# A change to a kernel

A Trainium2 kernel in Tile. Each change is traced through the code before it is run; then its result is given, and at the end why.

## The inputs

From the reference program:

~~~python
D_MODEL = 1024
BATCH = 1
SEQ = 256
DEPTH = 2
CHUNK = 64
MEM_LEN = 256
HEAD_GROUP = 64
A_WIDTH = 384
B_WIDTH = 320
C_WIDTH = 320
MIX_WIDTH = A_WIDTH + B_WIDTH + C_WIDTH
N_MIX_GROUPS = MIX_WIDTH // HEAD_GROUP
C_GROUPS = C_WIDTH // HEAD_GROUP
A_KERNEL = 31
B_KERNEL = 3
GMLP_BLOCK = 128
PROJ_WIDTH = 2 * A_WIDTH + 3 * B_WIDTH + 2 * C_WIDTH
X_HEADS = 4
X_HEAD_DIM = D_MODEL // X_HEADS
D_FF = 2816
N_EXPERTS = 8
TOP_K = 2
D_EXPERT = 3584
N_DENSE = (DEPTH + 1) // 2
N_MOE = DEPTH // 2
EPS = 1e-6
kernel_name = "hybrid_conv_gmlp_moe_encoder"
_drawn_inputs = setup_inputs
def setup_inputs(seed: int = 0) -> dict:
    key = jax.random.key(seed)
    ks = jax.random.split(key, 32)
    f32 = jnp.float32
    def nrm(k, shape, scale):
        return jax.random.normal(k, shape, f32) * scale
    def gain(k, shape):
        return 1.0 + 0.02 * jax.random.normal(k, shape, f32)
    return {
        "x": nrm(ks[0], (BATCH, SEQ, D_MODEL), 1.0),
        "mem": nrm(ks[1], (BATCH, MEM_LEN, D_MODEL), 1.0),
        "norm_mix_g": gain(ks[2], (DEPTH, D_MODEL)),
        "w_in": nrm(ks[3], (DEPTH, D_MODEL, PROJ_WIDTH), D_MODEL ** -0.5),
        "conv_a_w": nrm(ks[4], (DEPTH, A_KERNEL, A_WIDTH), A_KERNEL ** -0.5),
        "conv_a_b": nrm(ks[5], (DEPTH, A_WIDTH), 0.02),
        "ln_a_g": gain(ks[6], (DEPTH, A_WIDTH)),
        "ln_a_b": nrm(ks[7], (DEPTH, A_WIDTH), 0.02),
        "conv_b_w": nrm(ks[8], (DEPTH, B_KERNEL, B_WIDTH), B_KERNEL ** -0.5),
        "ln_c_g": gain(ks[9], (DEPTH, C_WIDTH)),
        "ln_c_b": nrm(ks[10], (DEPTH, C_WIDTH), 0.02),
        "gmlp_ws": nrm(ks[11], (DEPTH, C_GROUPS, GMLP_BLOCK, GMLP_BLOCK), GMLP_BLOCK ** -0.5),
        "gmlp_b": 1.0 + nrm(ks[12], (DEPTH, C_GROUPS, GMLP_BLOCK), 0.1),
        "mix_out_g": gain(ks[13], (DEPTH, MIX_WIDTH)),
        "w_mix_out": nrm(ks[14], (DEPTH, MIX_WIDTH, D_MODEL), MIX_WIDTH ** -0.5),
        "norm_x_g": gain(ks[15], (DEPTH, D_MODEL)),
        "norm_mem_g": gain(ks[16], (DEPTH, D_MODEL)),
        "w_xq": nrm(ks[17], (DEPTH, D_MODEL, D_MODEL), D_MODEL ** -0.5),
        "w_xkv": nrm(ks[18], (DEPTH, D_MODEL, 2 * D_MODEL), D_MODEL ** -0.5),
        "w_xo": nrm(ks[19], (DEPTH, D_MODEL, D_MODEL), D_MODEL ** -0.5),
        "norm_ffn_g": gain(ks[20], (DEPTH, D_MODEL)),
        "ffn_w_gate": nrm(ks[21], (N_DENSE, D_MODEL, D_FF), D_MODEL ** -0.5),
        "ffn_w_up": nrm(ks[22], (N_DENSE, D_MODEL, D_FF), D_MODEL ** -0.5),
        "ffn_w_down": nrm(ks[23], (N_DENSE, D_FF, D_MODEL), D_FF ** -0.5),
        "moe_router": nrm(ks[24], (N_MOE, D_MODEL, N_EXPERTS), D_MODEL ** -0.5),
        "moe_w_gate": nrm(ks[25], (N_MOE, N_EXPERTS, D_MODEL, D_EXPERT), D_MODEL ** -0.5),
        "moe_w_up": nrm(ks[26], (N_MOE, N_EXPERTS, D_MODEL, D_EXPERT), D_MODEL ** -0.5),
        "moe_w_down": nrm(ks[27], (N_MOE, N_EXPERTS, D_EXPERT, D_MODEL), D_EXPERT ** -0.5),
        "norm_final_g": gain(ks[28], (D_MODEL,)),
    }
def setup_inputs(seed=0):
    import zlib
    import numpy as np
    out = dict(_drawn_inputs(seed))
    spreads = {}
    factors = {'ln_c_g': 3.771,
     'ln_c_b': 3.247,
     'norm_x_g': 8.0,
     'norm_mem_g': 3.846,
     'norm_final_g': 7.483,
     'norm_ffn_g': 3.169}
    for name, (base, spread) in spreads.items():
        noise = np.random.default_rng([zlib.crc32(name.encode()), seed]).standard_normal(out[name].shape)
        drawn = base * np.exp(spread * noise) if base else spread * noise
        out[name] = __import__('jax').numpy.asarray(drawn.astype(out[name].dtype))
    for name, factor in factors.items():
        out[name] = (out[name] * factor).astype(out[name].dtype)
    return out
~~~

## The kernel

This version passes the check below. Parts that the changes do not touch are left out, as marked.

~~~python
import contextlib
import numpy as np
import concourse.bass as bass
from concourse import mybir
F32 = mybir.dt.float32
F32R = mybir.dt.float32r
BF16 = mybir.dt.bfloat16
I32 = mybir.dt.int32
# ... lines 9 to 14 stand in the diff
NT = S // P
KC = D // P
AW, BW, CW = 384, 320, 320
AK, BK = 31, 3
HEADS = 4
FF = 2816
NE = 8
# ... lines 22 to 24 left out
C_MIX, C_X, C_MEM, C_FFN, C_OUT = 0, 8, 16, 24, 32
# ... lines 26 to 29 left out
         "7 b s a k k k 4 m g 23 k k r k 42 k 86 v 31 t 14 v4 66"]
TAPS = [(3, 4, 1), (3, 4, 2)]
SCALE_A = [1, 1]
ATTEND = ["q0 q1 S0 q2 S1 T0 q3 O0 T1 S2 S3 O1.T2.T3.O2.O3.",
# ... lines 34 to 44 stand in the diff
    PE, ACT, DVE, POOL = nc.tensor, nc.scalar, nc.vector, nc.gpsimd
    with contextlib.ExitStack() as c:
        c.enter_context(tc.manual_schedule())
        cp = c.enter_context(tc.tile_pool(name="cp", bufs=1))
        rp = c.enter_context(tc.tile_pool(name="rp", bufs=R_BUFS))
        mp = c.enter_context(tc.tile_pool(name="mp", bufs=M_BUFS))
        hp = c.enter_context(tc.tile_pool(name="hp", bufs=SPLIT_BUFS))
        sp = c.enter_context(tc.tile_pool(name="sp", bufs=SMALL_BUFS))
        pp = c.enter_context(tc.tile_pool(name="pp", bufs=8, space=bass.MemoryType.PSUM))
        n_ = [0]
        def nm(s):
            n_[0] += 1
            return f"{s}{n_[0]}"
        def R(shape, dt=F32, s="r"):
            return rp.tile(shape, dt, name=nm(s), tag="r")
        def M(shape, dt=F32, s="m"):
            return mp.tile(shape, dt, name=nm(s), tag="m")
        def T(shape, dt=F32):
            return sp.tile(shape, dt, name=nm("t"), tag="t")
        def mm(s="mm"):
            return pp.tile([P, 512], F32, name=nm(s), tag="mm")
        h = [cp.tile([P, D], F32, name=f"h{t}") for t in range(NT)]
        ident = cp.tile([P, P], F32, name="ident")
        cct = cp.tile([P, 2 * NCC], F32, name="cct")
        warm = sp.tile([P, 1], F32, name="warm", tag="t")
        nc.gpsimd.memset(warm, 0.0)
        def table(f):
            ACT.activation(warm, warm, f)
        table(AF.Sigmoid)
        xraw = R([P, KC, S], s="xr")
        def load_first():
            nc.sync.dma_start(out=cct, in_=cc)
            for k0, k1 in ((0, 2), (2, 4), (4, 8)):
                nc.sync.dma_start(out=xraw[:, k0:k1], in_=xt_in[:, k0:k1])
        def load_rest():
            nc.sync.dma_start(out=h[0], in_=x[0:P, :])
            nc.sync.dma_start(out=h[1], in_=x[P:S, :])
            nc.sync.dma_start(out=ident, in_=ident_d)
# ... lines 83 to 85 left out
        def pop(n):
            while n and bg:
                q = bg.pop(0)
                q.pop(0)()
                if q:
                    bg.append(q)
                n -= 1
        class Stream:
            def __init__(self, srcs, ahead):
                self.src = srcs
# ... lines 96 to 101 stand in the diff
                    n = len(full)
                    r = R([P, n * w], s="w")
                    if self.nd:
                        nc.sync.dma_start(out=r, in_=a)
# ... lines 106 to 108 left out
                            if then and j == 0:
                                then()
                    self.raw[self.nd] = r
                    self.nd += 1
# ... lines 113 to 134 stand in the diff
            def many(self, n):
                return [self.get(held=j) for j in range(n)]
        def mm3(ps, ah, al, bh, bl, start, stop):
            PE.matmul(ps, ah, bh, start=start, stop=False)
            PE.matmul(ps, ah, bl, start=False, stop=False)
            PE.matmul(ps, al, bh, start=False, stop=stop)
        def tok(t):
            return slice(t * P, (t + 1) * P)
        def rsqrt(v, n):
            y, vh = T([P, n]), T([P, n])
            DVE.tensor_scalar(y.bitcast(I32), v.bitcast(I32), -0.5, RSQRT_SEED, op0=OP.mult, op1=OP.add)
            DVE.tensor_scalar(vh, v, -0.5, None, op0=OP.mult)
            a = T([P, n])
            for _ in range(3):
# ... lines 149 to 159 left out
        class Rms:
            def __init__(self, src):
                self.src = src
                self.nt = len(src)
                self.ss = T([P, self.nt, 2])
            def sq(self, t, n):
                src = self.src[t][:, n * 512:(n + 1) * 512]
                ACT.activation(M([P, 512], BF16, s="jk"), src, AF.Square, accum_out=self.ss[:, t, n:n + 1])
            def r(self):
                v = T([P, self.nt])
                DVE.tensor_tensor(v, self.ss[:, :, 0], self.ss[:, :, 1], op=OP.add)
                DVE.tensor_scalar(v, v, 1.0 / D, EPS, op0=OP.mult, op1=OP.add)
                return rsqrt(v, self.nt)
# ... lines 173 to 180 left out
        def evict_bank(items):
            for hi, lo, ps, g in items:
                ACT.activation(hi, ps, AF.Copy, scale=g)
            for hi, lo, ps, g in items:
                DVE.scalar_tensor_tensor(lo, ps, g, hi.bitcast(F32), op0=OP.mult, op1=OP.subtract)
        class XT:
            def __init__(self, s="xt"):
                self.t = [R([P, 2, 4, S], F32R, s=s) for _ in range(2)]
            def hi(self, k, sl=slice(None)):
                return self.t[k // 4][:, 0, k % 4, sl]
            def lo(self, k, sl=slice(None)):
# ... lines 192 to 200 left out
        class Norm:
            def __init__(self, l, gcol, split=True, more=()):
                self.l, self.g, self.split = l, gcol, split
                self.xt = XT() if split else None
                self.xf = None if split else R([P, KC, S], s="xf")
                self.rms = Rms(h + list(more))
            def T(self, t, k0s=(0, 4)):
                for k0 in k0s:
# ... lines 209 to 212 left out
                    src = [(k0 + j, ps[:, j * P:(j + 1) * P], col(self.l, self.g + k0 + j)) for j in range(4)]
# ... lines 214 to 226 left out
            def load(self, raw, k0, k1):
                ks = range(k0, k1)
                gs = [col(self.l, self.g + k) for k in ks]
                for k, g in zip(ks, gs):
                    ACT.activation(self.xt.hi(k), raw[:, k, :], AF.Copy, scale=g)
                for k, g in zip(ks, gs):
                    DVE.scalar_tensor_tensor(self.xt.lo(k), raw[:, k, :], g, self.xt.hi(k).bitcast(F32),
                                             op0=OP.mult, op1=OP.subtract)
# ... lines 235 to 237 left out
        def proj_cm(st, xt, ps):
            wh, wl = st.get()
# ... lines 240 to 245 left out
        def out_parts(parts, ks, accs, src, first, last, nxt):
            for t in range(NT):
                for n in range(2):
                    w = slice(n * 512, (n + 1) * 512)
                    for i, k in enumerate(ks):
                        a, b = src(k, t)
                        mm3(accs[t][n], a, b, parts[i][0][:, w], parts[i][1][:, w],
                            first and i == 0, last and i == len(ks) - 1)
                    if last:
                        residual(accs, t, n)
                        if t == 1 and n == 0:
                            nxt.T(0)
                        if (t, n) != (1, 1):
                            nxt.rms.sq(t, n)
        def banks():
            return [[mm("acc") for _ in range(2)] for _ in range(NT)]
        def project_out(st, order, src, nxt, hook):
            accs = banks()
            for i, k in enumerate(order[:-3]):
                hook(i)
# ... lines 266 to 272 stand in the diff
                self.m = R([P, NT, D], s="mem")
                nc.sync.dma_start(out=self.m, in_=mem.rearrange("(t p) d -> p t d", p=P))
            def rows(self):
                return [self.m[:, t, :] for t in range(NT)]
            def diag(self, r):
                m = M([P, 3, P], s="dg")
                self.d, self.one = m[:, 0:NT, :], m[:, NT, :]
                nc.gpsimd.memset(self.one, 1.0)
                for t in range(NT):
                    DVE.tensor_scalar(self.d[:, t, :], ident, r[:, t:t + 1], None, op0=OP.mult)
            def spread(self):
                ps = mm()
                for t in range(NT):
                    PE.matmul(ps[:, tok(t)], self.one, self.d[:, t, :], start=True, stop=True)
                ACT.activation(rb, ps[:, 0:S], AF.Copy)
        mr = MemRms()
        class KV:
            def __init__(self, l):
                self.l = l
                self.k = [None, None]
                self.v = [None, None]
                self.nk = 0
                self.nv = 0
                self.kept = {}
# ... lines 297 to 299 left out
            def keep_split(self, c):
                hi, lo = R([P, 2, 1024], F32R, s="khi"), R([P, 2, 1024], F32R, s="klo")
# ... lines 302 to 305 left out
            def load(self):
                self.mt = R([P, KC, S], s="mt")
                nc.sync.dma_start(out=self.mt, in_=mt_in)
# ... lines 309 to 334 left out
            def split_m(self, halves=(0, 1)):
                if halves[0] == 0:
                    self.ms = XT("ms")
                for i in halves:
                    t = self.ms.t[i]
                    src = self.mt[:, 4 * i:4 * i + 4, :]
                    ACT.activation(t[:, 0], src, AF.Copy)
                    DVE.tensor_tensor(t[:, 1], src, t[:, 0].bitcast(F32), op=OP.subtract)
            def v_head(self, st, mid=None):
# ... lines 344 to 348 left out
                parts = st.many(2)
# ... lines 350 to 366 left out
        def token_group(st, xt, nb, width, per, taps, hooks):
            ps = [[mm("z") for _ in range(nb)] for _ in range(NT)]
            for i in range(KC // per):
                wh, wl = st.get()
# ... lines 371 to 381 left out
        def mixer(l, st, kv, norm, start):
# ... lines 383 to 398 left out
            first = start()
# ... lines 400 to 408 left out
            def a_block(i, hooks):
                z = token_group(st, xt, 1, 2 * P, 4, TAPS[l][0], hooks)
                g = M([P, NT, P], s="g")
                sg = M([P, NT, P], s="sg")
# ... lines 413 to 425 left out
            for i in range(3):
                hook = {int(i == 1): todo.pop()} if todo else {0: first} if first else {}
# ... lines 428 to 430 left out
            hook = {0: todo.pop()}
# ... lines 432 to 479 left out
            def group_rms(c0, n, on_act):
# ... lines 481 to 494 left out
                def scale():
# ... lines 496 to 565 left out
            nxt = Norm(l, C_X, more=() if l else mr.rows())
            def hook(i):
                if i == SCALE_A[l]:
                    sc_a()
                if l == 0 and i < 4:
                    nxt.rms.sq(2 + i // 2, i % 2)
                if i == 4:
                    transpose_in(yt, y, l, C_OUT, KORD[5:8])
            project_out(st, KORD, lambda k, t: (yt.hi(k, tok(t)), yt.lo(k, tok(t))), nxt, hook)
            return nxt
        def attention(l, st, kv, norm, nxt):
# ... lines 577 to 591 left out
            def scores(hd):
# ... lines 593 to 599 left out
                src = ps
                if l == 0:
                    src = e
# ... lines 603 to 628 left out
            def values(hd):
# ... lines 630 to 635 left out
                if hd % 2 == 0:
                    o[hd // 2] = R([P, 2, 2, 2, S], F32R, s="o")
# ... lines 638 to 643 left out
            parts = ATTEND[l].split(".")
            def hook(i):
                for w in parts[i].split():
                    if w == "S0" and l == 0:
                        mr.spread()
                    acts[w[0]](int(w[1]))
            project_out(st, list(range(KC)), osrc, nxt, hook)
        later = []
        def pe_later(n=1):
            for _ in range(n):
# ... lines 654 to 660 stand in the diff
            def part(i, wh, wl, t):
                for j in range(per):
                    k = i * per + j
                    w = slice(j * s.w, (j + 1) * s.w)
                    a, b = s.x(k, t)
# ... lines 666 to 672 stand in the diff
                            mid()
# ... lines 674 to 700 stand in the diff
                return s.ah[t][:, fs], s.al[t][:, fs]
# ... lines 702 to 760 stand in the diff
            box = {}
            steps = []
            def first_mid():
                norm.T(1)
                table(AF.Silu)
# ... lines 766 to 772 stand in the diff
                if i == 0:
                    s.mid = first_mid
                s.before = before.get(i)
                if s.last:
# ... lines 777 to 788 stand in the diff
            rt = mct[:, 0:64].rearrange("p (k e) -> p k e", e=NE)
            earlier = mct[:, 64:128].rearrange("p (e f) -> p e f", f=NE)
            ps = mm()
            lp = ps[:, 0:NT * NE].rearrange("p (t e) -> p t e", t=NT)
            def logits(t, ks):
                for k in ks:
                    PE.matmul(lp[:, t, :], norm.xf[:, k, tok(t)], rt[:, k, :], start=k == 0, stop=k == KC - 1)
# ... lines 796 to 801 left out
            logits(0, range(4, KC))
            logits(1, range(KC))
            lg, rank = T([P, NT, NE]), T([P, NT, NE])
# ... lines 805 to 807 left out
            mine = lg.unsqueeze(3).to_broadcast([P, NT, NE, NE])
            DVE.tensor_tensor(a, other, mine, op=OP.is_gt)
            DVE.tensor_tensor(b, other, mine, op=OP.is_equal)
            DVE.tensor_tensor(b, b, earlier.unsqueeze(1).to_broadcast([P, NT, NE, NE]), op=OP.mult)
            DVE.tensor_tensor(a, a, b, op=OP.add)
            DVE.tensor_reduce(rank, a, axis=AX.X, op=OP.add)
            one, two, sel = T([P, NT, NE]), T([P, NT, NE]), T([P, NT, NE])
            selb = T([P, NT, NE], BF16)
            DVE.tensor_scalar(selb, rank, 1.5, None, op0=OP.is_lt)
            DVE.tensor_scalar(sel, rank, 1.5, None, op0=OP.is_lt)
            pc = mm()
            pos = pc[:, 0:NT * NE].rearrange("p (t e) -> p t e", t=NT)
            cnt = pc[:, 32:32 + NE]
            PE.matmul(pos[:, 0, :], tri[:, 0, :], selb[:, 0, :], start=True, stop=True)
            PE.matmul(pos[:, 1, :], tri[:, 1, :], selb[:, 0, :], start=True, stop=False)
            PE.matmul(pos[:, 1, :], tri[:, 0, :], selb[:, 1, :], start=False, stop=True)
            PE.matmul(cnt, tri[:, 1, :], selb[:, 0, :], start=True, stop=False)
# ... lines 825 to 830 stand in the diff
            def weights():
                POOL.tensor_scalar(one, rank, 0.5, None, op0=OP.is_lt)
                POOL.tensor_tensor(two, sel, one, op=OP.subtract)
                POOL.tensor_tensor(a, two, one, op=OP.subtract)
                POOL.tensor_tensor(a, a, lg, op=OP.mult)
                for w in (4, 2):
                    POOL.tensor_tensor(a[:, :, 0:w], a[:, :, 0:w], a[:, :, w:2 * w], op=OP.add)
                POOL.tensor_tensor(dm, a[:, :, 0:1], a[:, :, 1:2], op=OP.add)
                for t in range(NT):
                    ACT.activation(ex[:, t:t + 1], dm[:, t, :], AF.Exp, scale=r[:, t:t + 1])
                table(AF.Silu)
            def combine():
                mxc = T([P, 1])
                DVE.tensor_reduce(mxc, cnt, axis=AX.X, op=OP.max)
                DVE.tensor_copy(nmax, mxc)
                DVE.tensor_scalar(w1, ex, 1.0, None, op0=OP.add)
                DVE.reciprocal(w1, w1)
                DVE.tensor_tensor(w2, w1, ex, op=OP.mult)
                for t in range(NT):
# ... lines 850 to 856 stand in the diff
                nc.sync.dma_start(out=self.g, in_=gfin)
                self.rms = Rms(h)
            def r(self):
                v, y, a, ss = T([P, NT]), T([P, NT]), T([P, NT]), self.rms.ss
                DVE.tensor_tensor(v, ss[:, :, 0], ss[:, :, 1], op=OP.add)
                DVE.tensor_scalar(v, v, 1.0 / D, EPS, op0=OP.mult, op1=OP.add)
                DVE.reciprocal(y, v)
                ACT.activation(y, y, AF.Sqrt)
                DVE.tensor_tensor(a, y, y, op=OP.mult)
                DVE.tensor_tensor(a, a, v, op=OP.mult)
                DVE.tensor_scalar(a, a, -0.5, 1.5, op0=OP.mult, op1=OP.add)
                DVE.tensor_tensor(y, y, a, op=OP.mult)
                return y
            def all(self, part):
                for t, n in ((0, 0), (1, 0), (0, 1), (1, 1)):
                    part(t, n)
                    self.rms.sq(t, n)
                r = self.r()
                for t in range(NT):
                    for n in range(2):
                        w = slice(n * 512, (n + 1) * 512)
                        x = self.x[:, t, w]
# ... lines 879 to 885 stand in the diff
                slot = here
            xg, scat = {}, {}
            fin = Final()
            def save():
                saved.append(R([P, NT, D], s="hs"))
                for t in range(NT):
                    ACT.activation(saved[0][:, t, :], h[t], AF.Copy)
            def gather(e):
# ... lines 894 to 906 stand in the diff
                        kk = slice((k0 + j) * P, (k0 + j + 1) * P)
                        for t in range(NT):
# ... lines 909 to 915 stand in the diff
                    for t in range(NT):
                        PE.transpose(ps[:, tok(t)], box["pg"][:, 1, t, :], ident)
                    scat[e] = M([P, S], F32R, s="sc")
                    ACT.activation(scat[e], ps[:, 0:S], AF.Copy)
                return [one_hot, lambda: block(0), lambda: block(4), back]
            def finish(e):
                y = []
                def half(n, acc):
                    if not n:
                        y.append(R([P, 2, D], F32R, s="y"))
                    w = slice(n * 512, (n + 1) * 512)
                    evict_hl(y[0][:, 0, w], y[0][:, 1, w], acc)
                def part(t, n):
                    ps = mm()
                    w = slice(n * 512, (n + 1) * 512)
                    sc = scat[e][:, tok(t)]
                    PE.matmul(ps, sc, y[0][:, 0, w], start=True, stop=False)
                    PE.matmul(ps, sc, y[0][:, 1, w], start=False, stop=True)
                    DVE.scalar_tensor_tensor(h[t][:, w], ps, comb[:, t, e:e + 1], h[t][:, w],
                                             op0=OP.mult, op1=OP.add)
                def done():
                    if e == NE - 1:
                        fin.all(part)
                        return
                    later.append(lambda: None)
                    for n in range(2):
                        for t in range(NT):
                            later.append(lambda t=t, n=n: part(t, n))
                return half, done
            def prepare(e):
# ... lines 946 to 951 stand in the diff
                later.append(most)
            for i, f in enumerate(first):
                f()
                if i == 0:
                    for _ in range(presplit):
# ... lines 957 to 984 stand in the diff
        def group(l):
            return seq(wa[l], 2, 1024) + seq(wb[l], 2, 3 * BW) + seq(wc[l], 2, 2 * CW)
        def rest(l, a):
            f = tuple(x == "1" for x in FULL[l])
            n = l * KEPT
# ... lines 990 to 992 left out
        st = Stream(group(0) + rest(0, wl0) + seq(wff, 2, 1024) + seq(wk1[0:1], 1, 1024, one[0]) + group(1)
                    + seq(wk1[1:2], 1, 1024, one[1]) + rest(1, wl1) + seq(wmoe, 2, 1024), 3)
# ... lines 995 to 1009 left out
        nxt = Norm(0, C_FFN)
        attention(0, st, kv, norm, nxt)
        st.ahead = 4
        kv1 = KV(1)
        norm, nxt = nxt, Norm(1, C_MIX)
        steps = {0: [kv1.load], 1: [kv1.prep], 2: [kv1.split_m]}
        for c in range(KEPT):
            steps.setdefault(c + 1, []).append(lambda c=c: kv1.keep_load(c))
            steps.setdefault(c + 2, []).insert(0, lambda c=c: kv1.keep_split(c))
        dense_ffn(st, norm, nxt, {i: lambda fs=fs: [f() for f in fs] for i, fs in steps.items()})
        st.ahead = 3
        load_moe()
        norm = nxt
        def start1():
            kv1.k_block(st)
            table(AF.Sigmoid)
            norm.T(1)
            norm.stats()
        norm = mixer(1, st, kv1, norm, start1)
        nxt = Norm(1, C_FFN, split=False)
# ... lines 1030 to 1036 stand in the diff
def _halves(blocks):
    a = np.stack(blocks)
    n = a.shape[0]
    return np.ascontiguousarray(a.reshape(n // 2, 2, P, 1024).transpose(0, 2, 1, 3).reshape(n // 2, P, 2048))
def _cm(w, cols):
    return w[:, cols].reshape(KC, P, P).transpose(1, 0, 2).reshape(P, 1024)
def _groups(a):
    w = a["w_in"]
    ga = np.stack([_halves([
        np.concatenate([w[l][:, o + i * P:o + (i + 1) * P] for o in (0, AW)], 1)
# ... lines 1047 to 1049 left out
    for c0, n in ((2 * AW, 3 * BW), (2 * AW + 3 * BW, 2 * CW)):
        v = w[:, :, c0:c0 + n]
        out.append(np.ascontiguousarray(
            v.reshape(2, KC // 2, 2, P, n).transpose(0, 1, 3, 2, 4).reshape(2, KC // 2, P, 2 * n)))
    return out
def _dense(l, a):
    def r(o, n):
        return list(range(o, o + n))
# ... lines 1058 to 1071 left out
def _ffn_blocks(wg, wu, wd, spl):
    def up(w, c0, n):
        per = 1024 // n
        b = w[:, c0:c0 + n].reshape(KC // per, per, P, n)
        return [b[i].transpose(1, 0, 2).reshape(P, 1024) for i in range(KC // per)]
# ... lines 1077 to 1079 left out
def _pipeline(steps):
    blocks = []
    prev = None
    for g, u, d in steps:
# ... lines 1084 to 1086 left out
        prev = d
    return blocks + prev
def _layout(a):
# ... lines 1090 to 1099 left out
    steps = []
# ... lines 1101 to 1104 left out
    cc = np.zeros((2, P, NCC), np.float32)
    tk = np.zeros((2, P, 2048), np.float32)
    for l in range(2):
        for o, n in ((C_MIX, "norm_mix_g"), (C_X, "norm_x_g"), (C_MEM, "norm_mem_g"), (C_FFN, "norm_ffn_g"),
                     (C_OUT, "mix_out_g")):
            cc[l, :, o:o + KC] = a[n][l].reshape(KC, P).T
# ... lines 1111 to 1117 left out
        for n in ("ln_a_g", "ln_a_b", "ln_c_g", "ln_c_b"):
            v = a[n][l]
            tk[l, :, o:o + v.size] = v[None, :]
            o += v.size
# ... lines 1122 to 1132 stand in the diff
    return f
_INS = ["x", "x_t", "mem", "mem_t", "wa", "wb", "wc", "wl0", "wk1", "wl1", "wff", "wmoe", "cc", "tk", "moec", "ident", "gfin"]
_OUTS = [((S, D), "float32")]
def kernel(**inputs):
# ... lines 1137 to 1142 left out
    for name in _INS:
        a = np.ascontiguousarray(laid[name])
        arrays[f"in_{name}_dram"] = a
        args.append(nc.dram_tensor(f"in_{name}_dram", a.shape, mybir.dt.from_np(a.dtype), kind="ExternalInput").ap())
    for i, (shape, dtype) in enumerate(_OUTS):
        dt = mybir.dt.from_np(np.dtype(dtype))
        args.append(nc.dram_tensor(f"out_{i}_dram", shape, dt, kind="ExternalOutput").ap())
# ... lines 1150 to 1153 left out
~~~

## The check

Each version is built for the chip and then run in the instruction-level simulator with its race detector on. The run must end, and the outputs must be finite and agree with the reference within bounds. A version can fail by a data race, a semaphore race, a deadlock, NaN or inf, wrong values, a read of memory that it has not written, or a refusal by the build. The simulator fills memory that was never written with NaN and refuses most reads of bytes that still belong to an earlier tile. Tile gives a tile its slot at its first write; tiles of one tag take their slots in the order in which the code first writes them, while other ready work may be reordered; a deadlock over slots is found when the kernel is built.

## Change 1, to the kernel above

~~~diff
--- before.py
+++ after.py
@@ -9,6 +9,7 @@
 AF = mybir.ActivationFunctionType
 OP = mybir.AluOpType
 AX = mybir.AxisListType
+PE_ = mybir.EngineType.PE
 P = 128
 D = 1024
 S = 256
@@ -34,11 +35,12 @@
           "q0 q1 S0 q2 T0 S1 q3 T1 O0 S2 S3 O1..T2 T3.O2 O3.."]
 FULL = ["1111111110001100", "0110001111101100"]
 SPL = [(j * 512, min(512, FF - j * 512)) for j in range((FF + 511) // 512)]
-KEPT = 3
-R_BUFS = 18
-M_BUFS = 5
-SPLIT_BUFS = 5
+KEPT = 2
+R_BUFS = 16
+M_BUFS = 8
+SPLIT_BUFS = 3
 SPLIT_AHEAD = 3
+HALF = 64
 SMALL_BUFS = 24
 def trunk(tc, x, xt_in, mem, mt_in, wa, wb, wc, wl0, wk1, wl1, wff, wmoe, cc, tk, moec, ident_d, gfin, out):
     nc = tc.nc
@@ -96,6 +98,8 @@
                 self.parts = [(i, j, w, f) for i, (_, w, full) in enumerate(srcs) for j, f in enumerate(full)]
                 self.ahead = ahead
                 self.raw, self.split, self.nd, self.ns, self.i = {}, {}, 0, 0, 0
+                self.tiles = {}
+                self.wide = False
             def dma(self, upto, then=None):
                 while self.nd < min(upto, len(self.src)):
                     a, w, full = self.src[self.nd]
@@ -113,22 +117,31 @@
             def do_split(self):
                 c, j, w, full = self.parts[self.ns]
                 self.dma(c + 1)
-                r = self.raw[c][:, j * w:(j + 1) * w]
                 if full:
-                    self.split[self.ns] = r
+                    self.split[self.ns] = self.raw[c][:, j * w:(j + 1) * w]
                     self.ns += 1
                     self.dma(c + self.ahead)
                     return
-                hi = hp.tile([P, w], F32R, name=nm("hi"), tag="hi")
-                lo = hp.tile([P, w], F32R, name=nm("lo"), tag="lo")
-                ACT.activation(hi, r, AF.Copy)
-                DVE.tensor_tensor(lo, r, hi.bitcast(F32), op=OP.subtract)
-                self.split[self.ns] = (hi, lo)
-                self.ns += 1
+                n = len(self.src[c][2])
+                if c not in self.tiles:
+                    self.tiles = {c: (hp.tile([P, n * w], F32R, name=nm("hi"), tag="hi"),
+                                      hp.tile([P, n * w], F32R, name=nm("lo"), tag="lo"))}
+                hi, lo = self.tiles[c]
+                m = n - j if self.wide else 1
+                ws = slice(j * w, (j + m) * w)
+                r = self.raw[c][:, ws]
+                ACT.activation(hi[:, ws], r, AF.Copy)
+                DVE.tensor_tensor(lo[:, ws], r, hi[:, ws].bitcast(F32), op=OP.subtract)
+                for i in range(j, j + m):
+                    ws = slice(i * w, (i + 1) * w)
+                    self.split[self.ns] = hi[:, ws], lo[:, ws]
+                    self.ns += 1
                 self.dma(c + self.ahead)
             def get(self, held=0):
                 i = self.i
-                while self.ns < min(i + 1 + SPLIT_AHEAD, i - held + SPLIT_BUFS, len(self.parts)):
+                c0 = self.parts[i - held][0]
+                while (self.ns < min(i + 1 + SPLIT_AHEAD, len(self.parts))
+                       and self.parts[self.ns][0] < c0 + SPLIT_BUFS):
                     self.do_split()
                 self.i += 1
                 return self.split.pop(i)
@@ -266,7 +279,7 @@
                 out_parts([st.get()], [k], accs, src, i == 0, False, None)
             hook(KC - 3)
             out_parts(st.many(3), order[-3:], accs, src, False, True, nxt)
-        mct = cp.tile([P, 256], F32, name="mct")
+        mct = cp.tile([P, 512], F32, name="mct")
         rb = mct[:, 0:S]
         class MemRms:
             def load(self):
@@ -654,7 +667,7 @@
                 if later:
                     later.pop(0)()
         class Step:
-            ahead = before = mid = r = nxt = half = done = order = None
+            ahead = before = mid = nxt = half = done = None
         def up(st, s, accs, mid=None):
             np_ = s.w // 128
             per = 1024 // s.w
@@ -666,7 +679,7 @@
                     mm3(accs[t][:, 0:s.w], a, b, wh[:, w], wl[:, w], k == 0, k == KC - 1)
             if mid:
                 parts = st.many(np_)
-                for t in range(s.nt):
+                for t in range(NT):
                     for i in range(np_):
                         part(i, *parts[i], t)
                         if t == 0 and i == np_ // 2 - 1:
@@ -674,27 +687,23 @@
             else:
                 for i in range(np_):
                     w = st.get()
-                    for t in range(s.nt):
+                    for t in range(NT):
                         part(i, *w, t)
         def act_T(s):
             s.ah, s.al = [], []
-            if s.nt > 1:
-                both = R([P, NT, 2, 512], F32R, s="ah")
-            for t in range(s.nt):
+            both = R([P, NT, 2, 512], F32R, s="ah")
+            for t in range(NT):
                 ps = mm()
                 for f in range(s.w // P):
                     PE.transpose(ps[:, f * P:(f + 1) * P], s.a[t][:, f * P:(f + 1) * P], ident)
-                if s.nt > 1:
-                    ah, al = both[:, t, 0], both[:, t, 1]
-                else:
-                    ah, al = M([P, 512], F32R, s="ah"), M([P, 512], F32R, s="al")
+                ah, al = both[:, t, 0], both[:, t, 1]
                 evict_hl(ah[:, 0:s.w], al[:, 0:s.w], ps[:, 0:s.w])
                 s.ah.append(ah)
                 s.al.append(al)
         def down(st, s, hook=None):
             nf = s.w // P
             if s.first:
-                s.box["acc"] = [[mm("acc") for _ in range(2)] for _ in range(s.nt)]
+                s.box["acc"] = banks()
             accs = s.box["acc"]
             def src(f, t):
                 fs = slice(f * P, (f + 1) * P)
@@ -702,59 +711,35 @@
             if s.nxt:
                 out_parts(st.many(nf), list(range(nf)), accs, src, False, True, s.nxt)
                 return
-            def part(f, t, n, wh, wl):
-                w = slice(n * 512, (n + 1) * 512)
-                mm3(accs[t][n], *src(f, t), wh[:, w], wl[:, w], s.first and f == 0, s.last and f == nf - 1)
-            if s.order:
-                parts = st.many(nf)
-                table(AF.Sqrt)
-                for f, n in s.order:
-                    part(f, 0, n, *parts[f])
-                    if f == nf - 1:
-                        s.half(n, accs[0][n])
-                s.done()
-                return
             for f in range(nf):
-                w = st.get()
-                for t in range(s.nt):
+                wh, wl = st.get()
+                for t in range(NT):
                     for n in range(2):
-                        part(f, t, n, *w)
-                        if s.half and f == nf - 1:
-                            s.half(n, accs[t][n])
+                        w = slice(n * 512, (n + 1) * 512)
+                        mm3(accs[t][n], *src(f, t), wh[:, w], wl[:, w], s.first and f == 0, False)
                 if f == nf // 2 - 1 and hook:
                     hook()
-            if s.done:
-                s.done()
         def swiglu(st, steps):
             prev = None
             for s in steps:
                 if s.before:
                     s.before()
-                if s.ahead:
-                    st.ahead = s.ahead
-                g = [mm() for _ in range(s.nt)]
+                g = [mm() for _ in range(NT)]
                 up(st, s, g, s.mid)
                 s.a = []
-                for t in range(s.nt):
+                for t in range(NT):
                     a = M([P, 512], s="a")
-                    ACT.activation(a[:, 0:s.w], g[t][:, 0:s.w], AF.Silu, scale=s.r(t) if s.r else 1.0)
+                    ACT.activation(a[:, 0:s.w], g[t][:, 0:s.w], AF.Silu, scale=s.r(t))
                     s.a.append(a)
-                pe_later()
                 if prev:
                     act_T(prev)
-                pe_later()
-                u = [mm() for _ in range(s.nt)]
+                u = [mm() for _ in range(NT)]
                 up(st, s, u)
-                for t in range(s.nt):
+                for t in range(NT):
                     a, b = s.a[t][:, 0:s.w], u[t][:, 0:s.w]
-                    if s.r:
-                        DVE.scalar_tensor_tensor(a, b, s.r(t), a, op0=OP.mult, op1=OP.mult)
-                    else:
-                        DVE.tensor_tensor(a, b, a, op=OP.mult)
-                pe_later()
+                    DVE.scalar_tensor_tensor(a, b, s.r(t), a, op0=OP.mult, op1=OP.mult)
                 if prev:
                     down(st, prev, None if s is not steps[-1] else lambda: act_T(s))
-                pe_later()
                 prev = s
             down(st, prev)
         def dense_ffn(st, norm, nxt, before):
@@ -766,7 +751,7 @@
                 norm.stats()
             for i, (c0, w) in enumerate(SPL):
                 s = Step()
-                s.w, s.nt, s.box = w, NT, box
+                s.w, s.box = w, box
                 s.x = lambda k, t: (norm.xt.hi(k, tok(t)), norm.xt.lo(k, tok(t)))
                 s.r = lambda t: norm.r[:, t:t + 1]
                 s.first, s.last = i == 0, i == len(SPL) - 1
@@ -777,12 +762,12 @@
                     s.nxt = nxt
                 steps.append(s)
             swiglu(st, steps)
-        iota = mct[:, 128:256]
+        slots, second, twice = mct[:, 128:256], mct[:, 256:384], mct[:, 384:512]
         tri = cp.tile([P, 2, P], BF16, name="tri")
         def load_moe():
             f = M([P, P], s="tri")
-            nc.sync.dma_start(out=mct, in_=moec[:, 0:256])
-            nc.sync.dma_start(out=f, in_=moec[:, 256:384])
+            nc.sync.dma_start(out=mct, in_=moec[:, 0:512])
+            nc.sync.dma_start(out=f, in_=moec[:, 512:640])
             nc.gpsimd.tensor_copy(tri[:, 0, :], f)
             nc.gpsimd.memset(tri[:, 1, :], 1.0)
         def route(norm):
@@ -825,6 +810,10 @@
             PE.matmul(cnt, tri[:, 1, :], selb[:, 1, :], start=False, stop=True)
             slot = cp.tile([P, NT, NE], F32, name="slot")
             DVE.scalar_tensor_tensor(slot, pos, 1.0, sel, op0=OP.add, op1=OP.mult)
+            many = cp.tile([P, NE], F32, name="many")
+            DVE.tensor_scalar(many, cnt, HALF + 0.5, None, op0=OP.is_gt)
+            manyi = cp.tile([P, NE], I32, name="manyi")
+            DVE.tensor_copy(manyi, many)
             comb = cp.tile([P, NT, NE], F32, name="comb")
             nmax = cp.tile([P, 1], I32, name="nmax")
             a, dm, ex, w1, w2 = T([P, NT, NE]), T([P, NT, 1]), T([P, NT]), T([P, NT]), T([P, NT])
@@ -850,7 +839,7 @@
                     DVE.tensor_scalar(one[:, t, :], one[:, t, :], w1[:, t:t + 1], None, op0=OP.mult)
                     DVE.scalar_tensor_tensor(comb[:, t, :], two[:, t, :], w2[:, t:t + 1], one[:, t, :],
                                              op0=OP.mult, op1=OP.add)
-            return (slot, comb, nmax, r, []), weights, combine
+            return (slot, comb, nmax, r, [], many, manyi), weights, combine
         class Final:
             def load(self):
                 self.x, self.g = R([P, NT, D], s="fin"), R([P, D], s="gf")
@@ -879,7 +868,7 @@
                         DVE.scalar_tensor_tensor(x, h[t][:, w], r[:, t:t + 1], self.g[:, w], op0=OP.mult, op1=OP.mult)
                         nc.sync.dma_start(out=out[t * P:(t + 1) * P, w], in_=x)
         def moe_pass(l, st, routed, base, presplit=0, early=None, most=None):
-            slot, comb, nmax, r, saved = routed
+            slot, comb, nmax, r, saved, many, manyi = routed
             if base:
                 here = T([P, NT, NE])
                 DVE.tensor_scalar(here, slot, -float(base), None, op0=OP.add)
@@ -894,13 +883,16 @@
                 box = {}
                 def one_hot():
                     pg = M([P, 2, NT, P], s="pg")
+                    iota = M([P, P], s="io")
+                    DVE.scalar_tensor_tensor(iota, second, 1.0 if base else many[:, e:e + 1], slots,
+                                             op0=OP.mult, op1=OP.add)
                     for t in range(NT):
                         DVE.tensor_scalar(pg[:, 0, t, :], iota, slot[:, t, e:e + 1], r[:, t:t + 1],
                                           op0=OP.is_equal, op1=OP.mult)
                     for t in range(NT):
                         DVE.tensor_scalar(pg[:, 1, t, :], iota, slot[:, t, e:e + 1], None, op0=OP.is_equal)
                     box["pg"] = pg
-                    xg[e] = R([P, 2, KC, P], F32R, s="xg")
+                    xg[e] = R([P, KC, 2, P], F32R, s="xg")
                 def block(k0):
                     ps = mm()
                     for j in range(4):
@@ -909,7 +901,7 @@
                             src = saved[0][:, t, kk] if saved else h[t][:, kk]
                             PE.matmul(ps[:, j * P:(j + 1) * P], src, box["pg"][:, 0, t, :],
                                       start=t == 0, stop=t == NT - 1)
-                    evict_bank([(xg[e][:, 0, k0 + j], xg[e][:, 1, k0 + j], ps[:, j * P:(j + 1) * P],
+                    evict_bank([(xg[e][:, k0 + j, 0], xg[e][:, k0 + j, 1], ps[:, j * P:(j + 1) * P],
                                  col(l, C_FFN + k0 + j)) for j in range(4)])
                 def back():
                     ps = mm()
@@ -946,6 +938,7 @@
                 first, *rest = gather(e)
                 first()
                 later.extend(rest)
+            st.wide = True
             first = gather(0)
             later.append(first.pop())
             if most:
@@ -957,28 +950,121 @@
                         st.do_split()
                     if early:
                         early()
-            steps = []
             nj = FE // 512
+            vs = {}
+            def load_flag(e):
+                vs[e] = None if base else nc.values_load(manyi[0:1, e:e + 1], engines=[PE_], min_val=0, max_val=1)
+            def arms(e):
+                return (1,) if vs[e] is None else tc.Switch({PE_: vs[e]}, 2)
+            def product(e, x, out, items, first, last):
+                for many_ in arms(e):
+                    if many_:
+                        ops = [(a, w) for f, wh, wl in items for a, w in ((x(f, 0), wh), (x(f, 1), wh))]
+                        ops += [(x(f, 0), wl) for f, wh, wl in items]
+                    else:
+                        ops = [(x(f, None), w) for i in (1, 2) for f, *w in
+                               [(f, None, wh, wl) for f, wh, wl in items] for w in (w[i],)]
+                    for i, (a, w) in enumerate(ops):
+                        PE.matmul(out, a, w, start=first and i == 0, stop=last and i == len(ops) - 1,
+                                  skip_group_check=True)
+            def column(a, i):
+                return a[:, 0] if i == 0 else a[:, 1] if i == 1 else a.rearrange("p i s -> p (i s)")[:, HALF:HALF + P]
+            class Block:
+                def __init__(self, e, j):
+                    self.e, self.first, self.last = e, j == 0, j == nj - 1
+                def up(self, out):
+                    for c in range(2):
+                        items = []
+                        for i, (wh, wl) in enumerate(st.many(2)):
+                            items += [(4 * c + 2 * i + q, wh[:, q * 512:(q + 1) * 512], wl[:, q * 512:(q + 1) * 512])
+                                      for q in range(2)]
+                        product(self.e, lambda k, i: column(xg[self.e][:, k], i), out, items, c == 0, c == 1)
+                def copy(self, ps):
+                    m = M([P, 512], s="gu")
+                    ACT.activation(m, ps, AF.Copy)
+                    return m
+                def turn(self, m):
+                    ps = mm()
+                    for many_ in arms(self.e):
+                        for f in range(4):
+                            w = slice(f * P, (f + 1) * P)
+                            if many_:
+                                PE.transpose(ps[:, w], m[:, w], ident)
+                            else:
+                                PE.matmul(ps[:, w], m[:, w], twice, start=True, stop=True, skip_group_check=True)
+                    return ps
+                def gate(self):
+                    g = mm()
+                    self.up(g)
+                    self.g = self.copy(g)
+                def gated(self):
+                    ps = self.turn(self.g)
+                    self.g = M([P, 512], s="sg")
+                    ACT.activation(self.g, ps, AF.Silu)
+                def value(self):
+                    u = mm()
+                    self.up(u)
+                    self.u = self.copy(u)
+                def hidden(self):
+                    ps = self.turn(self.u)
+                    DVE.tensor_tensor(self.g, ps, self.g, op=OP.mult)
+                    self.a = R([P, 4, 2, P], F32R, s="ah")
+                    hi, lo = self.a[:, :, 0], self.a[:, :, 1]
+                    v = self.g.rearrange("p (f s) -> p f s", f=4)
+                    ACT.activation(hi, v, AF.Copy)
+                    DVE.tensor_tensor(lo, v, hi.bitcast(F32), op=OP.subtract)
+                def down(self, box, hook=None):
+                    if self.first:
+                        box["acc"] = [mm("acc") for _ in range(2)]
+                    acc = box["acc"]
+                    end = self.last and self.e == NE - 1
+                    if self.last:
+                        half, done = finish(self.e)
+                    if end:
+                        table(AF.Sqrt)
+                    for c in range(2):
+                        parts = st.many(2)
+                        for n in range(2):
+                            w = slice(n * 512, (n + 1) * 512)
+                            items = [(2 * c + i, wh[:, w], wl[:, w]) for i, (wh, wl) in enumerate(parts)]
+                            product(self.e, lambda f, i: column(self.a[:, f], i), acc[n], items,
+                                    self.first and c == 0, self.last and c == 1)
+                            if self.last and c == 1:
+                                half(n, acc[n])
+                        if c == 0 and hook:
+                            hook()
+                    if self.last:
+                        done()
+            prev = None
+            boxes = {e: {} for e in range(NE)}
+            load_flag(0)
             for e in range(NE):
-                box = {}
                 for j in range(nj):
-                    s = Step()
-                    s.w, s.nt, s.box = 512, 1, box
-                    s.x = lambda k, t, e=e: (xg[e][:, 0, k], xg[e][:, 1, k])
-                    s.first, s.last = j == 0, j == nj - 1
-                    if s.last:
-                        s.half, s.done = finish(e)
-                    if s.last and e == NE - 1:
-                        s.before = fin.load
-                        s.order = ((0, 0), (0, 1), (1, 0), (1, 1), (2, 0), (3, 0), (2, 1), (3, 1))
-                    if j == nj - 1 and e + 1 < NE:
-                        s.before = lambda e=e + 1: prepare(e)
+                    b = Block(e, j)
+                    if j == nj - 1:
+                        if e + 1 < NE:
+                            prepare(e + 1)
+                            load_flag(e + 1)
+                        else:
+                            fin.load()
                     if (e, j) == (1, 0) and not base:
-                        s.before = save
+                        save()
                     if (e, j) == (0, nj - 1):
-                        s.ahead = R_BUFS - 4
-                    steps.append(s)
-            swiglu(st, steps)
+                        st.ahead = R_BUFS - 6
+                    b.gate()
+                    pe_later()
+                    if prev:
+                        prev.hidden()
+                    pe_later()
+                    b.value()
+                    pe_later()
+                    b.gated()
+                    last = (e, j) == (NE - 1, nj - 1)
+                    if prev:
+                        prev.down(boxes[prev.e], b.hidden if last else None)
+                    pe_later()
+                    prev = b
+            prev.down(boxes[prev.e])
         def seq(a, n, w, full=None):
             full = full or (False,) * (n * a.shape[0])
             return [(a[i], w, full[i * n:(i + 1) * n]) for i in range(a.shape[0])]
@@ -1030,7 +1116,7 @@
         attention(1, st, kv1, norm, nxt)
         st.ahead = R_BUFS - 1
         routed, weights, combine = route(nxt)
-        moe_pass(1, st, routed, 0, 3, weights, combine)
+        moe_pass(1, st, routed, 0, 2, weights, combine)
         nv = nc.values_load(routed[2][0:1, 0:1], min_val=0, max_val=S)
         with tc.If(nv > P):
             moe_pass(1, Stream(seq(wmoe, 2, 1024), 5), routed, P)
@@ -1122,11 +1208,13 @@
         tk[l, :, o:] = a["gmlp_ws"][l].transpose(2, 0, 1).reshape(P, 640)
     f["cc"] = np.ascontiguousarray(cc.transpose(1, 0, 2).reshape(P, 2 * NCC))
     f["tk"] = tk
-    mc = np.zeros((P, 384), np.float32)
+    mc = np.zeros((P, 640), np.float32)
     mc[:, 0:64] = a["moe_router"][0].reshape(KC, P, NE).transpose(1, 0, 2).reshape(P, 64)
     mc[:, 64:128] = np.tril(np.ones((NE, NE), np.float32), -1).reshape(1, 64)
-    mc[:, 128:256] = np.arange(1, P + 1, dtype=np.float32)[None]
-    mc[:, 256:384] = np.triu(np.ones((P, P), np.float32), 1)
+    mc[:, 128:256] = np.tile(np.arange(1, 65, dtype=np.float32), 2)[None]
+    mc[:, 320:384] = 64.0
+    mc[:, 384:512] = np.tile(np.eye(64, dtype=np.float32), (2, 2))
+    mc[:, 512:640] = np.triu(np.ones((P, P), np.float32), 1)
     f["moec"] = mc
     f["ident"] = np.eye(P, dtype=np.float32)
     f["gfin"] = np.ascontiguousarray(np.broadcast_to(a["norm_final_g"][None], (P, D)))
~~~

### Trace

1. The diff in its order:
   - Constants: `PE_` is added, `KEPT` 3 to 2, `R_BUFS` 18 to 16, `M_BUFS` 5 to 8, `SPLIT_BUFS` 5 to 3 and `HALF` = 64.
   - `Stream`: `hi`/`lo` become tiles for a whole chunk. `wide` splits the rest of a chunk at once, and `get` is bounded by chunks.
   - `mct` grows to 512 columns.
   - The dense `up`, `act_T`, `down` and `swiglu` lose their MoE branches and the `pe_later` calls.
   - `load_moe` and the host `moec` get a new column layout. `route` adds `many` and `manyi`.
   - `one_hot` builds `iota`, and `xg` becomes [P, KC, 2, P].
   - The MoE loop uses `Block`, `tc.Switch` on PE, and `ah` from tag "r". Presplit goes 3 to 2, and ahead becomes R_BUFS - 6.

2. Space. R slots are 8 KiB, so -16 KiB. M slots are 2 KiB (`pg` is 2*2*128*4), so +6. The split pool was 2*5*4 = 40 and is now 2*3*8 = 48, so +8. `mct` adds 1 KiB, and `many` and `manyi` are tiny. The sum is about -1 KiB, so space does not grow.

3. Split slots. Can a tile be overwritten or never freed? `self.parts[self.ns][0] < c0 + SPLIT_BUFS` keeps live chunks to c0, c0+1 and c0+2, which is three. `many(4)` starting on an odd part spans three chunks of two and fits, so part i is always split before `self.split.pop(i)`. At the end of attention, `many(3)` ends with i-2 in chunk c_last-1, so only the first MoE chunk w0 is split. The presplit of 2 adds w1 and w2, giving three live. The first `get` has ns = 6 against i+4 = 4 and splits nothing. At i = 3, c0 is w1, so w3 is split into w0's slot, after `product` for c=0 has emitted w0's readers. The order is sound.

4. `wide` with a partly split chunk: `m = n - j` covers the rest, and the loop fills one entry per part. `self.tiles` still holds chunk c at j = 1, because only a new chunk replaces it. This holds.

5. R slots, 16 of them. After `st.ahead = 15`, a wide split of chunk c leaves raws c+1 to c+14, which is 14. With `xg[0]` that is 15, and with one `ah` it is 16. Is a second `ah` live then? `hidden` of j-1 is followed by its `down` before the next `hidden`, so one is live until the very last block.

6. At (0, 6) `xg[1]` is created, but its first write is in `block`, popped after `gate`. Ahead is then 10, so `gate` takes two chunks without new loads: 12 raws, xg0, xg1 and `ah` make 15. At (1, 0) there are 9 raws, xg1, `hs`, `ah` and `y`, which is 13. At e = 7 the stream is running out, so `fin` (2), `y`, two `ah`, xg and `hs` fit. No slot cycle appears.

7. M slots, 8. At (0, 6): sg5, u5, scat0, pg and iota, then g6 once iota is released. `hidden` frees sg5 and u5, then u6, sg6 and scat1 arrive. The peak stays at about six. PSUM: two acc banks, a product bank, a turn bank, a part or block bank, and `pc` until `combine`. That is at most six of eight.

8. Values with few tokens (cnt ≤ 64). `many` = 0, so iota is 1..64 twice, and slots s and s+64 hold the same token. `column(a, None)` takes columns 64 to 191 of [hi | lo], which are hi of tokens 1..64 and then lo of tokens 1..64. The product with `wh` and `wl` gives rows 0-63 = hi·w and rows 64-127 = lo·w. In the comprehension `w` is [None, wh, wl], so `w[1]` is wh and `w[2]` is wl. The first operation has start and the last has stop, over all 128 output partitions in both arms.

9. `turn` computes m.T @ `twice`, with `twice` = eye(64) tiled 2 by 2. Column s is m[s mod 64] + m[64 + s mod 64], duplicated in both halves. The gate is summed before Silu, since `gate` copies raw sums and `gated` activates afterwards. `hidden` leaves duplicated columns, so `column(self.a[:, f], None)` is again right. `a` has shape [P, 2, P] per f.

10. Down leaves a hi part and a lo part in rows s and s+64. Is the sum lost? `pg[:, 1]` matches both s and s+64, so `scat` adds both rows in `part`. With many tokens iota is 1..128, `second` being 64 only in 320:384, and the three-product arm is the old arithmetic. With base set, `1.0 if base` gives 1..128 and `arms` returns (1,). Unselected slots hold 0 and match nothing.

11. Who writes the new names? `many` comes from `cnt` after its stop matmul and `manyi` from `many`, both in `route` before `load_flag(0)`. `slots`, `second` and `twice` arrive by `moec[:, 0:512]`, with `tri` at 512:640, matching the host array. `rb` still occupies mct[:, 0:256], and the DMA over it is tracked as one tile.

12. Operands. `column` gives F32R against F32R weights, and `turn` is F32 against F32. `DVE.tensor_tensor(self.g, ps, self.g)` has one PSUM input. No POOL instruction touches PSUM; the Trainium skill's PSUM page says that engine has no access there. Each matmul output is at most 512 fp32, within one bank.

13. Groups in `Switch`. Each arm writes the same bank with the same start and stop pattern, and only one arm runs. The Trainium skill's PSUM page says a first matmul clears the bits of its whole bank and quadrants. In `turn`, four groups with start share a bank but use disjoint columns and are each complete, so nothing is lost. The waits of the two arms and the tile's first write inside an arm belong to the builder, which no printed line shows; the registers of eight flags likewise.

14. `h` ordering: `block` for e = 1 is popped in iteration (0, 6). `save` runs at (1, 0) before `finish(0)` queues its parts. Later gathers read `saved[0]`. `fin.all` runs after both `half` calls. The dense path loses only `pe_later`, and the printed appends to `later` are all in `moe_pass`.

15. `KEPT` = 2 frees two 8 KiB tiles, the same count as the cut in R_BUFS. The host layout and the flags for the kept blocks are in lines left out, so no finding rests on them.

16. No fault is established. The riskiest new access is the weight tile reuse together with the slot peak of 16 in expert 0, closed by `< c0 + SPLIT_BUFS` and by `hidden` preceding `down` with one `ah` live. The forecast is that it passes, with the leftover risk in the PE switch and the hidden `KEPT` lines.

Verdict before the run: it passes the check (chance of passing: 75 in 100).

### Result

The version passed the check. It also gave the right result on a Trainium2 chip.

## Why change 1 passed

A near version deadlocked:

~~~text
DeadlockException: Deadlock detected!
Tile klo422_3047 (needed by I-3049, InstTensorTensor from kernel.py::318) is waiting for a slot of tag 'r' of pool 'rp' (bufs=15); all of that tag's slots are held by khi359_2590, khi391_2821, khi421_3046, klo360_2591, klo392_2822, ms361_2596, ms362_2597, mt297_2165, w393_2827, w411_2934, w414_2966, w417_3000, w420_3032, xt190_1430, xt191_1431.
If the tiles on a line above must be live at the same time, raise bufs= for their tag or give some of them another tag.
  line 1239, in kernel: with _tile.TileContext(nc) as tc:
~~~

From that version to this one:

~~~diff
--- before.py
+++ after.py
@@ -36,7 +36,7 @@
 FULL = ["1111111110001100", "0110001111101100"]
 SPL = [(j * 512, min(512, FF - j * 512)) for j in range((FF + 511) // 512)]
-KEPT = 3
-R_BUFS = 15
-M_BUFS = 7
+KEPT = 2
+R_BUFS = 16
+M_BUFS = 8
 SPLIT_BUFS = 3
 SPLIT_AHEAD = 3
@@ -52,5 +52,4 @@
         mp = c.enter_context(tc.tile_pool(name="mp", bufs=M_BUFS))
         hp = c.enter_context(tc.tile_pool(name="hp", bufs=SPLIT_BUFS))
-        ap = c.enter_context(tc.tile_pool(name="ap", bufs=2))
         sp = c.enter_context(tc.tile_pool(name="sp", bufs=SMALL_BUFS))
         pp = c.enter_context(tc.tile_pool(name="pp", bufs=8, space=bass.MemoryType.PSUM))
@@ -129,5 +128,5 @@
                                       hp.tile([P, n * w], F32R, name=nm("lo"), tag="lo"))}
                 hi, lo = self.tiles[c]
-                m = n if self.wide else 1
+                m = n - j if self.wide else 1
                 ws = slice(j * w, (j + m) * w)
                 r = self.raw[c][:, ws]
@@ -1010,5 +1009,5 @@
                     ps = self.turn(self.u)
                     DVE.tensor_tensor(self.g, ps, self.g, op=OP.mult)
-                    self.a = ap.tile([P, 4, 2, P], F32R, name=nm("ah"), tag="ah")
+                    self.a = R([P, 4, 2, P], F32R, s="ah")
                     hi, lo = self.a[:, :, 0], self.a[:, :, 1]
                     v = self.g.rearrange("p (f s) -> p f s", f=4)
@@ -1052,5 +1051,5 @@
                         save()
                     if (e, j) == (0, nj - 1):
-                        st.ahead = R_BUFS - 4
+                        st.ahead = R_BUFS - 6
                     b.gate()
                     pe_later()
~~~

The most fragile place is the second layer's key preparation inside `dense_ffn`. The tiles from `keep_split` stay live there next to `kv1.load`, `split_m`, the weight stream and the normalised input, all in tag 'r'.

In the near version `klo422_3047` found 15 of 15 slots held: five `khi`/`klo`, two `ms`, one `mt`, five `w` and two `xt`. The waiting tile is the sixth of the kept tiles, so that moment asks for 16 slots. It had `KEPT = 3` and `R_BUFS = 15`.

This version has `KEPT = 2` and `R_BUFS = 16`. The loop `for c in range(KEPT)` no longer adds the third `keep_split`, so the third `khi`/`klo` pair is never made. Against the passing parent, 18 slots lose two and the kept tiles lose two (six to four). The near version lost three slots and no kept tile.

Moving `ah` out of `ap` raises demand only in the MoE loop. The deciding rule, from the message, is that tiles of a tag live together must fit its `bufs`. Since both numbers changed, no run shows whether either alone suffices.

The trace in hindsight. The forecast was right. Step 15 touched the deciding place: it matched the two tiles freed by `KEPT = 2` with the cut of two in `R_BUFS`. It did not count the live tiles in the dense phase; the long slot counts of steps 5 and 6 cover only the MoE loop, and step 16 put the main risk in expert 0. Steps 13 and 15 rested partly on builder behaviour or left-out lines. The pass settles that the switch arms and flag registers build and run, and that the kept-block layout agrees with the reference; the chip result was right too.

To carry over. When a change cuts the slots of a shared tag, count the long-lived tiles in every phase that uses it, here the kept key tiles in the dense phase as well as the rewritten MoE loop.
